# A change to a kernel

A Trainium2 kernel in Tile. Each change is traced through the code before it is run; then its result is given, and at the end why.

## The inputs

From the reference program:

~~~python
D_MODEL = 1024
BATCH = 1
SEQ = 1024
DEPTH = 2
DEC_BATCH = 8
DEC_SEQ = 1
PAST_LEN = 1024
PAGE_SIZE = 128
N_MIXERS = 2
N_GLA_LAYERS = (DEPTH + 1) // 2
N_SWA_LAYERS = DEPTH // 2
D_FF = 4 * D_MODEL
NORM_EPS = 1e-6
GLA_HEADS = 4
GLA_DK = D_MODEL // 2
GLA_DV = D_MODEL
GLA_DK_HEAD = GLA_DK // GLA_HEADS
GLA_DV_HEAD = GLA_DV // GLA_HEADS
GLA_GATE_RANK = 16
GLA_TAU = 16.0
GLA_CHUNK = 64
GLA_IN = 2 * GLA_DK + 2 * GLA_DV + GLA_GATE_RANK
SWA_HEAD_DIM = 64
SWA_HEADS = D_MODEL // SWA_HEAD_DIM
SWA_KV_HEADS = 4
SWA_GROUP = SWA_HEADS // SWA_KV_HEADS
SWA_WINDOW = 128
SWA_BLOCK = 128
SWA_QKV = (SWA_HEADS + 2 * SWA_KV_HEADS) * SWA_HEAD_DIM
ROPE_THETA = 500000.0
ROPE_DIM = SWA_HEAD_DIM // 4
kernel_name = 'hybrid_gla_swa_sink_decoder_step'
_drawn_inputs = setup_inputs
def setup_inputs(seed: int = 0) -> dict:
    key = jax.random.key(seed)
    ks = jax.random.split(key, 24)
    f32 = jnp.float32
    def nrm(k, shape, scale):
        return jax.random.normal(k, shape, f32) * scale
    def gains(k, n, d):
        return 1.0 + 0.05 * jax.random.normal(k, (n, d), f32)
    win_buf = min(SWA_WINDOW, PAST_LEN)
    return {
        'x_prompt': nrm(ks[0], (BATCH, SEQ, D_MODEL), 1.0),
        'x_sample': nrm(ks[1], (DEC_BATCH, DEC_SEQ, D_MODEL), 1.0),
        'state_gla': nrm(ks[2], (N_GLA_LAYERS, DEC_BATCH, GLA_HEADS, GLA_DK_HEAD, GLA_DV_HEAD), 0.5),
        'cache_swa_k': nrm(ks[3], (N_SWA_LAYERS, DEC_BATCH, win_buf, SWA_KV_HEADS, SWA_HEAD_DIM), 1.0),
        'cache_swa_v': nrm(ks[4], (N_SWA_LAYERS, DEC_BATCH, win_buf, SWA_KV_HEADS, SWA_HEAD_DIM), 1.0),
        'gla_w_in': nrm(ks[5], (N_GLA_LAYERS, D_MODEL, GLA_IN), D_MODEL ** -0.5),
        'gla_w_gate2': nrm(ks[6], (N_GLA_LAYERS, GLA_GATE_RANK, GLA_DK), GLA_GATE_RANK ** -0.5),
        'gla_b_gate': nrm(ks[7], (N_GLA_LAYERS, GLA_DK), 0.1),
        'gla_g_head': gains(ks[8], N_GLA_LAYERS, GLA_DV_HEAD),
        'gla_w_out': nrm(ks[9], (N_GLA_LAYERS, GLA_DV, D_MODEL), GLA_DV ** -0.5),
        'swa_w_qkv': nrm(ks[10], (N_SWA_LAYERS, D_MODEL, SWA_QKV), D_MODEL ** -0.5),
        'swa_b_qkv': nrm(ks[11], (N_SWA_LAYERS, SWA_QKV), 0.02),
        'swa_sinks': nrm(ks[12], (N_SWA_LAYERS, SWA_HEADS), 1.0),
        'swa_w_out': nrm(ks[13], (N_SWA_LAYERS, SWA_HEADS * SWA_HEAD_DIM, D_MODEL), (SWA_HEADS * SWA_HEAD_DIM) ** -0.5),
        'swa_b_out': nrm(ks[14], (N_SWA_LAYERS, D_MODEL), 0.02),
        'norm_mix_pre': gains(ks[15], DEPTH, D_MODEL),
        'norm_mix_post': gains(ks[16], DEPTH, D_MODEL),
        'norm_ffn_pre': gains(ks[17], DEPTH, D_MODEL),
        'norm_ffn_post': gains(ks[18], DEPTH, D_MODEL),
        'ffn_w_up': nrm(ks[19], (DEPTH, D_MODEL, D_FF), D_MODEL ** -0.5),
        'ffn_w_down': nrm(ks[20], (DEPTH, D_FF, D_MODEL), D_FF ** -0.5),
    }
def setup_inputs(seed=0):
    import zlib
    import numpy as np
    out = dict(_drawn_inputs(seed))
    spreads = {}
    factors = {'swa_sinks': 5.59}
    for name, (base, spread) in spreads.items():
        noise = np.random.default_rng([zlib.crc32(name.encode()), seed]).standard_normal(out[name].shape)
        drawn = base * np.exp(spread * noise) if base else spread * noise
        out[name] = __import__('jax').numpy.asarray(drawn.astype(out[name].dtype))
    for name, factor in factors.items():
        out[name] = (out[name] * factor).astype(out[name].dtype)
    return out
~~~

## The kernel

This version passes the check below. Parts that the changes do not touch are left out, as marked.

~~~python
from collections import deque
from contextlib import ExitStack
from types import SimpleNamespace
import numpy as np
import concourse.bass as bass
import concourse.tile as tile
from concourse import mybir
from concourse.masks import make_identity
from concourse._compat import with_exitstack
F32 = mybir.dt.float32
F32R = mybir.dt.float32r
AF = mybir.ActivationFunctionType
ALU = mybir.AluOpType
AX = mybir.AxisListType
PSUM = bass.MemoryType.PSUM
DRAM = bass.MemoryType.DRAM
P = 128
D = 1024
KT = D // P
DFF = 4096
EPS = 1e-6
NS = 8
NEG = -1e30
GH = 4
DV = 256
RANK = 16
HD = 64
HB = 4
RING = 5
WB = 4
PB = 4
PT = 2
WS = 3
# ... lines 34 to 45 left out
SS = 0.4
SA = 1.0
SB = 1.1
SLB = 1.5
Y1 = 0.35
YR = 1.0
YS = 3.5
YP = 5.0
YN = 2.3
YG = 5.3
YD = 5.0
PACE = 4.75
# ... lines 58 to 67 left out
):
    nc = tc.nc
    A = SimpleNamespace(i=0, b0=0, nb=4, ns=NS, N=520, chunks=[(0, 256), (256, 264)])
    B = SimpleNamespace(i=1, b0=4, nb=4, ns=0, N=512, chunks=[(0, 512)])
    NMAX = 520
    TB = 512
    def r(ap):
        return ap.bitcast(F32)
    const = ctx.enter_context(tc.tile_pool(name="const", bufs=1))
    wpool = ctx.enter_context(tc.tile_pool(name="wpool", bufs=2))
    apool = ctx.enter_context(tc.tile_pool(name="apool", bufs=1))
    npool = ctx.enter_context(tc.tile_pool(name="npool", bufs=1))
    ps_lin = ctx.enter_context(tc.tile_pool(name="ps_lin", bufs=3, space=PSUM))
    ps_aux = ctx.enter_context(tc.tile_pool(name="ps_aux", bufs=5, space=PSUM))
    dpool = ctx.enter_context(tc.tile_pool(name="dpool", bufs=1, space=DRAM))
    def aux(shape, name):
        return ps_aux.tile(shape, F32, tag="aux", name=name)
    nc.scalar.preload_act_table_set("natural_log_exp_and_others")
    ident = const.tile([P, P], F32, name="ident")
    make_identity(nc, ident)
    ones = const.tile([P, P], F32, name="ones")
    nc.gpsimd.memset(ones, 1.0)
    ones_r = const.tile([P, P], F32R, name="ones_r")
    nc.scalar.copy(out=ones_r, in_=ones)
    eps_t = const.tile([P, 1], F32, name="eps_t")
    nc.gpsimd.memset(eps_t, EPS)
    def load_cols(src, n, name):
        t = const.tile([P, n], F32, name=name)
        nc.gpsimd.dma_start(out=t, in_=src.rearrange("(k p) -> p k", p=P),
                            allow_slow_non_contiguous=True)
        return t
    def halved(t, n, name):
        o = const.tile([P, n], F32, name=name)
        tc.keep_in_program_order(nc.vector.tensor_scalar_mul(o, t, -0.5))
        return o
    g8 = const.tile([KT, P], F32, name="g8")
    nc.scalar.dma_start(out=g8, in_=n_mix_pre[0].rearrange("(k p) -> k p", p=P))
    g1 = const.tile([P, KT], F32, name="g1")
# ... lines 106 to 108 left out
    xs = [dpool.tile([P, KT, g.N], F32, name=f"xs{g.i}") for g in (A, B)]
    gains = {}
    bg_t = gh_t = bqkv_t = bo_t = bq8 = None
    def load_params():
# ... lines 113 to 122 left out
        bq8 = const.tile([P, 8], F32, name="bq8")
        pinned(nc.vector.tensor_scalar_mul(bq8, bqkv_t[:, 0:8], 0.125))
    bg = deque()
    class Task:
        def __init__(self, gen, scale):
            self.gen, self.scale, self.done = gen, scale, False
        def step(self):
            try:
                return next(self.gen) * self.scale
            except StopIteration:
                self.done = True
                return 0.0
    def add(gen, scale=1.0):
        t = Task(gen, scale)
        bg.append(t)
        return t
    def after(jobs, gen, scale=1.0):
        t = Task(gen, scale)
        return jobs[:-1] + [lambda: jobs[-1](post=lambda: bg.append(t))], t
    credit = [0.0]
    def tick(us):
        credit[0] += us
        while bg and credit[0] > 0:
            credit[0] -= bg[0].step()
            if bg[0].done:
                bg.popleft()
        if not bg:
            credit[0] = 0.0
    def need(*tasks):
        for t in tasks:
            while not t.done:
                t.step()
            if t in bg:
                bg.remove(t)
    pending = []
    def pinned(ins, pin=True):
        return tc.keep_in_program_order(ins) if pin else ins
    def fetch_w(st, w, row, col0, m):
        nc.sync.dma_start(out=st[:, :, :m],
                          in_=w[row:row + 512, col0:col0 + m].rearrange("(k p) m -> p k m", p=P))
    def prep(w, row0, kt, col0, m, dst=None, pin=False, sts=None, between=(), eng=None):
        parts = []
        n = kt // 4
        if sts is None and between:
            sts = [wpool.tile([P, 4, P], F32, tag="wst", name="wst", bufs=WS) for _ in range(n)]
            for hf, st in enumerate(sts):
                fetch_w(st, w, row0 + hf * 512, col0, m)
        for hf in range(n):
            if sts is None:
                st = wpool.tile([P, 4, P], F32, tag="wst", name="wst", bufs=WS)
# ... lines 173 to 175 left out
            if dst is None:
                wh = wpool.tile([P, 4, P], F32R, tag="wh", name="wh", bufs=WB)
                wl = wpool.tile([P, 4, P], F32R, tag="wl", name="wl", bufs=WB)
            else:
                wh, wl = dst
            pinned(nc.scalar.copy(out=wh[:, :, :m], in_=st[:, :, :m]), pin)
            pinned((eng or nc.vector).tensor_tensor(out=wl[:, :, :m], in0=st[:, :, :m], in1=r(wh[:, :, :m]),
                                                    op=ALU.subtract), pin)
            parts.append((wh, wl))
# ... lines 185 to 187 left out
    def mms(parts, kt, m, x, chunks, evac):
        xh, xl = x() if callable(x) else x
        for c0, n in chunks:
            ps = ps_lin.tile([P, 512], F32, tag="lin", name="psl")
            o = ps[:m, :n]
            for k in range(kt):
                wh, wl = parts[k // 4]
                nc.tensor.matmul(o, lhsT=wh[:, k % 4, :m], rhs=xh[:, k, c0:c0 + n],
                                 start=(k == 0), stop=False)
                nc.tensor.matmul(o, lhsT=wh[:, k % 4, :m], rhs=xl[:, k, c0:c0 + n],
                                 start=False, stop=False)
                nc.tensor.matmul(o, lhsT=wl[:, k % 4, :m], rhs=xh[:, k, c0:c0 + n],
                                 start=False, stop=(k == kt - 1))
            evac(o, c0, n)
    def fetch_z(w, col0):
        st = wpool.tile([P, 4, P], F32, tag="wst", name="wst", bufs=WS)
        st = st.rearrange("p a b -> p (a b)")[:, :KT * RANK].rearrange("p (k m) -> p k m", m=RANK)
        nc.sync.dma_start(out=st, in_=w[:, col0:col0 + RANK].rearrange("(k p) m -> p k m", p=P))
        return st
    def prep_z(st, pin=False):
        wz = gp.tile([P, KT, 2 * RANK], F32R, tag="wz", name="wz", bufs=1)
        wh, wl = wz[:, :, :RANK], wz[:, :, RANK:]
        pinned(nc.scalar.copy(out=wh, in_=st), pin)
        pinned(nc.vector.tensor_tensor(out=wl, in0=st, in1=r(wh), op=ALU.subtract), pin)
        return wz
    def mms_z(wz, x, chunks, evac):
        xh, xl = x() if callable(x) else x
        for c0, n in chunks:
            ps = ps_lin.tile([P, 512], F32, tag="lin", name="psz")
            for k in range(KT):
                hi = (ps[:2 * RANK, :n], wz[:, k, :], xh)
                lo = (ps[:RANK, :n], wz[:, k, :RANK], xl)
                for i, (o, w, xx) in enumerate((hi, lo) if k < KT - 1 else (lo, hi)):
                    nc.tensor.matmul(o, lhsT=w, rhs=xx[:, k, c0:c0 + n],
                                     start=(k == 0 and i == 0), stop=(k == KT - 1 and i == 1))
            evac(ps[:2 * RANK, :n], c0, n)
# ... lines 224 to 237 left out
    def run_pending():
        while pending:
            run_one()
    def lin(w, row0, col0, x, g, evac, m=P, kt=KT, needs=(), pre=None, post=None, chunks=None,
            parts=None):
        while pending and sum(j.kt // 4 for j in pending) + last_run[0] + kt // 4 > WB:
            run_one()
        if parts is None:
            parts = prep_z(fetch_z(w, col0)) if m == RANK else prep(w, row0, kt, col0, m)
        pending.append(SimpleNamespace(parts=parts, kt=kt, m=m, x=x, chunks=chunks or g.chunks, evac=evac,
                                       needs=needs, pre=pre, post=post))
    def new_xn(g):
        h = apool.tile([P, KT, g.N], F32R, tag=f"xh{g.i}", name=f"xh{g.i}")
        l = apool.tile([P, KT, g.N], F32R, tag=f"xl{g.i}", name=f"xl{g.i}")
        return h, l
    def new_big(g, name):
        return apool.tile([P, KT, g.N], F32, tag=f"big{g.i}", name=f"{name}{g.i}")
    def split(h, l, src):
        nc.scalar.copy(out=h, in_=src)
        nc.vector.tensor_tensor(out=l, in0=src, in1=r(h), op=ALU.subtract)
    def nt(n, name):
        return npool.tile([P, NMAX], F32, tag="nt", name=name, bufs=3)[:, :n]
    def rstd_gen(src, ntile, chunks, N, dim, box):
        acc = npool.tile([P, NMAX], F32, tag="nacc", name="nacc", bufs=1)[:, :N]
# ... lines 262 to 269 left out
        ah = npool.tile([P, NMAX], F32R, tag="nrs", name="nah", bufs=1)[:, :N]
        al = npool.tile([P, NMAX], F32R, tag="nt", name="nal", bufs=3)[:, :N]
        split(ah, al, acc)
        yield YS
        rs = npool.tile([P, NMAX], F32, tag="nrs", name="nrs", bufs=1)[:, :N]
# ... lines 275 to 288 left out
    def pre_norm(src, g, gain, h, l):
        box = []
        yield from rstd_gen(src, KT, g.chunks, g.N, D, box)
        rs = box[0]
        for k in range(KT):
            t = nt(g.N, "nxn")
            nc.vector.scalar_tensor_tensor(out=t, in0=src[:, k, :], scalar=gain[:, k:k + 1],
                                           in1=rs, op0=ALU.mult, op1=ALU.mult)
            split(h[:, k, :], l[:, k, :], t)
            yield YN
    def post_norm(y, g, gain, residual):
        box = []
        yield from rstd_gen(y, KT, g.chunks, g.N, D, box)
        rs = box[0]
        for k in range(KT):
            nc.vector.scalar_tensor_tensor(out=y[:, k, :], in0=y[:, k, :], scalar=gain[:, k:k + 1],
                                           in1=rs, op0=ALU.mult, op1=ALU.mult)
            residual(k)
            yield YN
    def from_scratch(y, g):
        def add_x(k):
            xt = nt(g.N, "nx")
            nc.scalar.dma_start(out=xt, in_=xs[g.i][:, k, :])
            nc.vector.tensor_tensor(out=y[:, k, :], in0=y[:, k, :], in1=xt, op=ALU.add)
        return add_x
    def from_input(y, g):
        def add_x(k):
            xt = npool.tile([P, 4, P], F32, tag="nt", name="nxi", bufs=3)
            nc.scalar.dma_start(out=xt, in_=x_prompt[0, g.b0 * P:(g.b0 + 4) * P, k * P:(k + 1) * P].rearrange(
                "(n p) d -> p n d", p=P))
            pt = aux([P, 4, P], "pxi")
            for n in range(4):
                nc.tensor.transpose(pt[:, n, :], xt[:, n, :], ident)
            o = y[:, k, :TB].rearrange("p (n t) -> p n t", t=P)
            nc.vector.tensor_tensor(out=o, in0=o, in1=pt, op=ALU.add)
        return add_x
    def norms(g, gpost, gpre, box, residual=from_scratch):
        y = g.y
        yield from post_norm(y, g, gpost, residual(y, g))
        nc.gpsimd.dma_start(out=xs[g.i], in_=y)
        h, l = new_xn(g)
        box.append((h, l))
        yield from pre_norm(y, g, gpre, h, l)
    gla_stack = ExitStack()
    gp = gla_stack.enter_context(tc.tile_pool(name="gla", bufs=1))
    reset = gp.tile([P, 4, P], F32, name="reset")
    nc.gpsimd.memset(reset, 1.0)
    nc.gpsimd.memset(reset[:, :, 0:1], 0.0)
    att_sb = gp.tile([P, 4, P], F32, name="att_sb")
    nc.gpsimd.memset(att_sb, 0.0)
    cm = gp.tile([P, P], F32, name="cm")
    nc.gpsimd.dma_start(out=cm, in_=cmask)
    scr = new_big(B, "scr").rearrange("p k n -> p (k n)")
    rsA, xsm, zt = scr[:, 0:NMAX], scr[:, NMAX:NMAX + 128], scr[:, NMAX + 128:NMAX + 392]
    xtk = [scr[:, D:2 * D], scr[:, 3 * D:4 * D]]
    A.rt = const.tile([P, 5], F32, name="rtA")
    carry = gp.tile([P, GH, DV], F32, name="carry")
    k3 = gp.tile([72, NS, P], F32R, name="k3")
    km = scr[:NS, 2 * D:3 * D].rearrange("p (b d) -> p b d", b=NS)
    v3 = gp.tile([72, DV], F32R, name="v3")
    qm = gp.tile([P, NS, 2 * NS], F32R, name="qm")
    fold = gp.tile([2 * NS, NS], F32, name="fold")
# ... lines 351 to 355 left out
    QS = float(P) ** -0.5
    wg3 = gp.tile([96, 512], F32R, name="wg3")
    def load_gate():
        wgs = gp.tile([96, 512], F32, tag="osb", name="wgs", bufs=1)
        for i in range(6):
            nc.gpsimd.dma_start(out=wgs[i * RANK:(i + 1) * RANK, :], in_=w_gate2[0])
        pinned(nc.scalar.copy(out=wg3, in_=wgs))
        pinned(nc.vector.tensor_tensor(out=wg3[64:96], in0=wgs[64:96], in1=r(wg3[64:96]), op=ALU.subtract))
    def factors(ss, n, y):
        ms, u = ss[:, 3:3 + n], ss[:, 6:6 + n]
        nc.vector.tensor_scalar(out=ms, in0=ss[:, 0:n], scalar1=1.0 / D, scalar2=EPS, op0=ALU.mult, op1=ALU.add)
        nc.scalar.activation(out=y, in_=ms, func=AF.Ln)
        nc.scalar.activation(out=y, in_=y, func=AF.Exp, scale=-0.5)
        nc.vector.tensor_tensor(out=u, in0=y, in1=ms, op=ALU.mult)
        nc.vector.tensor_tensor(out=u, in0=u, in1=y, op=ALU.mult)
        nc.vector.tensor_scalar(out=u, in0=u, scalar1=-0.5, scalar2=1.5, op0=ALU.mult, op1=ALU.add)
        nc.vector.tensor_tensor(out=y, in0=y, in1=u, op=ALU.mult)
    def squares(ss, i, tile, rows=P):
        jk = gp.tile([P, D], F32, tag="Sp", name="xsq", bufs=1)
        return nc.scalar.activation(out=jk[:rows], in_=tile[:rows], func=AF.Square, accum_out=ss[:rows, i:i + 1])
    def turn_pair(k, tiles, h, l, c0, pin):
        pt = aux([P, 2, 256], "xT")
        for i in range(2):
            for q in range(2):
                nc.tensor.transpose(pt[:, q, i * P:(i + 1) * P], tiles[i][:, (k + q) * P:(k + q + 1) * P], ident)
        for q in range(2):
            hk, lk, g_ = h[:, k + q, c0:c0 + 256], l[:, k + q, c0:c0 + 256], g1[:, k + q:k + q + 1]
            pinned(nc.scalar.activation(out=hk, in_=pt[:, q, :], func=AF.Copy, scale=g_), pin)
            pinned(nc.vector.scalar_tensor_tensor(out=lk, in0=pt[:, q, :], scalar=g_, in1=r(hk),
                                                  op0=ALU.mult, op1=ALU.subtract), pin)
        return pt
    def fetch(g, n, tile):
        row = (g.b0 + n) * P
        nc.sync.dma_start(out=tile, in_=x_prompt[0, row:row + P, :])
    def load_a(h, l, pair, tiles):
        c0 = pair * 256
        ns = NS if pair == 1 else 0
        n = 3 if ns else 2
        ss = gp.tile([P, 9], F32, tag="xss", name="xss", bufs=4)
        if ns:
            nc.gpsimd.memset(ss, 1.0)
            pt = aux([P, KT, NS], "xTs")
            for k in range(KT):
                nc.tensor.transpose(pt[:, k, :], tiles[2][:NS, k * P:(k + 1) * P], ident[:NS, :NS])
            t = xsm[:, 0:KT * NS].rearrange("p (k s) -> p k s", s=NS)
            u = xsm[:, KT * NS:2 * KT * NS].rearrange("p (k s) -> p k s", s=NS)
            nc.vector.tensor_copy(out=u, in_=pt)
            nc.gpsimd.dma_start(out=xs[0][:, :, TB:TB + NS], in_=u)
            nc.vector.tensor_tensor(out=t, in0=u, in1=g1.unsqueeze(2).to_broadcast([P, KT, NS]), op=ALU.mult)
            split(h[:, :, TB:TB + NS], l[:, :, TB:TB + NS], t)
        prs = aux([P, 512], "prs")
        squares(ss, 0, tiles[0])
        raw = []
        for k in range(0, KT, 2):
            raw.append(turn_pair(k, tiles, h, l, c0, True))
            yield
        pinned(squares(ss, 1, tiles[1]))
        if ns:
            pinned(squares(ss, 2, tiles[2], NS))
        y = A.rt[:, 2 * pair:2 * pair + n]
        factors(ss, n, y)
        N = 256 + ns
        dg = nt(N, "dg")
        for i in range(2):
            nc.vector.tensor_scalar_mul(dg[:, i * P:(i + 1) * P], ident, y[:, i:i + 1])
        nc.tensor.matmul(prs[:, :256], lhsT=ones, rhs=dg[:, :256], start=True, stop=True)
        if ns:
            nc.vector.tensor_scalar_mul(dg[:NS, 256:N], ident[:NS, :NS], y[:NS, 2:3])
            nc.tensor.matmul(prs[:, 256:N], lhsT=ones[:NS], rhs=dg[:NS, 256:N], start=True, stop=True)
        nc.scalar.copy(out=rsA[:, c0:c0 + N], in_=prs[:, :N])
        for k, pt in zip(range(0, KT, 2), raw):
            t = gp.tile([P, NMAX], F32, tag="qd" if k < 4 else "ki", name="xr", bufs=2)
            t = t[:, :512].rearrange("p (k t) -> p k t", t=256)
            pinned(nc.scalar.copy(out=t, in_=pt))
            nc.scalar.dma_start(out=xs[0][:, k:k + 2, c0:c0 + 256], in_=t)
    def load_b():
        h, l = new_xn(B)
        xB.append((h, l))
        for pair in range(2):
            ss = gp.tile([P, 9], F32, tag="xss", name="xss", bufs=4)
            for i in range(2):
                fetch(B, 2 * pair + i, xtk[i])
            yield YD
            for i in range(2):
                squares(ss, i, xtk[i])
            y = const.tile([P, 2], F32, name=f"rtB{pair}")
            factors(ss, 2, y)
            yield YD
            for i in range(2):
                nc.scalar.activation(out=xtk[i], in_=xtk[i], func=AF.Copy, scale=y[:, i:i + 1])
                yield YN
            for k in range(0, KT, 2):
                turn_pair(k, xtk, h, l, pair * 256, False)
                yield YN
    def gla_part1(g, x, needs, early=None):
        cell = {}
        def pre_z():
            g.z3 = gp.tile([96, NMAX], F32R, tag="z3", name="z3", bufs=1)
            g.gate = {}
        def ev_z(ps, c0, n):
            z = g.z3[:, c0:c0 + n]
            if g.rs is not None:
                t = zt[:2 * RANK, :n]
                nc.vector.tensor_tensor(out=t, in0=ps, in1=g.rs[:2 * RANK, c0:c0 + n], op=ALU.mult)
                ps = t
            nc.scalar.copy(out=z[0:32], in_=ps)
            nc.scalar.copy(out=z[64:96], in_=ps)
            nc.vector.tensor_tensor(out=z[32:64], in0=ps, in1=r(z[0:32]), op=ALU.subtract)
        def pre_r():
            if early is None:
                g.sr = new_big(g, "sr")
            cell["gate"] = gla_gate(g, 0)
            next(cell["gate"])
        def silu():
            for hf in range(2):
                v = g.sr[:, 4 * hf:4 * hf + 4, :]
                nc.scalar.activation(out=v, in_=v, func=AF.Silu)
            tc.keep_in_program_order(nc.scalar.preload_act_table_set("natural_log_exp_and_others"))
        hooks = {3: lambda: next(cell["gate"], None), 7: silu}
        def ev_r(t):
            def f(ps, c0, n):
                o = g.sr[:, t, c0:c0 + n]
                if g.rs is None:
                    nc.scalar.copy(out=o, in_=ps)
                else:
                    pinned(nc.vector.tensor_tensor(out=o, in0=ps, in1=g.rs[:, c0:c0 + n], op=ALU.mult),
                           t == 0 and c0 == 0)
            return f
        t0 = 0
        if early is None:
            lin(w_in[0], 0, 3072, x, g, ev_z, m=RANK, needs=needs, pre=pre_z)
        else:
            t0 = 2
            pre_z()
            tiles = [x0[:, n * D:(n + 1) * D] for n in range(4)] + [xtk[1]]
            h, l = new_xn(A)
            early.append((h, l))
            for n in range(2):
                fetch(A, n, tiles[n])
            first = load_a(h, l, 0, tiles[:2])
            w0 = prep(w_in[0], 0, KT, 2048, P, pin=True, between=[lambda: (next(first), next(first))])
            sts = [xtk[0][:, i * 512:i * 512 + 512].rearrange("p (k m) -> p k m", m=P) for i in range(2)]
            for st, row in zip(sts, (0, 512)):
                fetch_w(st, w_in[0], row, 2048 + P, P)
            st = fetch_z(w_in[0], 3072)
            for n in range(2, 4):
                fetch(A, n, tiles[n])
            nc.sync.dma_start(out=tiles[4][:NS], in_=x_sample[:, 0, :])
            next(first)
            next(first)
            w1 = prep(w_in[0], 0, KT, 2048 + P, P, pin=True, sts=sts, eng=nc.gpsimd)
            for _ in first:
                pass
            wz = prep_z(st, True)
            second = load_a(h, l, 1, tiles[2:])
            g.sr = new_big(g, "sr")
            for i, c in enumerate(g.chunks):
                mms(w0, KT, P, x, [c], ev_r(0))
                mms(w1, KT, P, x, [c], ev_r(1))
                if i == 0:
                    for _ in second:
                        pass
                mms_z(wz, x, [c], ev_z)
            load_gate()
            load_params()
            tick(14.0)
        for t in range(t0, 8):
            lin(w_in[0], 0, 2048 + t * P, x, g, ev_r(t), pre=pre_r if t == t0 else None, post=hooks.get(t))
    def gla_gate(g, hd):
        ta = gp.tile([P, NMAX], F32, tag="ta", name="ta")
        la = gp.tile([P, NMAX], F32, tag="la", name="la")
        b = bg_t[:, hd:hd + 1]
        for c0, n in g.chunks:
            pt = aux([P, 512], "pgate")
            nc.tensor.matmul(pt[:, :n], lhsT=wg3[:, hd * P:(hd + 1) * P], rhs=g.z3[:, c0:c0 + n],
                             start=True, stop=True)
            nc.scalar.activation(out=ta[:, c0:c0 + n], in_=pt[:, :n], func=AF.Abs, bias=b)
            nc.vector.tensor_scalar(out=la[:, c0:c0 + n], in0=pt[:, :n], scalar1=b, scalar2=0.0,
                                    op0=ALU.add, op1=ALU.min)
        N = g.N
        nc.scalar.activation(out=ta[:, :N], in_=ta[:, :N], func=AF.Exp, scale=-1.0)
        nc.scalar.activation(out=ta[:, :N], in_=ta[:, :N], func=AF.Ln, bias=1.0)
        nc.vector.tensor_tensor(out=la[:, :N], in0=la[:, :N], in1=ta[:, :N], op=ALU.subtract)
        yield 0
        nc.vector.tensor_tensor_scan(out=ta[:, :TB], data0=reset.rearrange("p b t -> p (b t)"),
                                     data1=la[:, :TB], initial=0.0, op0=ALU.mult, op1=ALU.add)
        cum = ta[:, :TB].rearrange("p (b t) -> p b t", t=P)
        mid = gp.tile([P, 4], F32, tag="mid", name="mid")
        nc.vector.tensor_copy(out=mid, in_=cum[:, :, 63])
        nc.vector.tensor_tensor(out=cum, in0=cum, in1=mid.unsqueeze(2).to_broadcast([P, 4, P]), op=ALU.subtract)
        av = gp.tile([P, 5 + NS], F32, tag="av", name="av", bufs=3)
        nc.vector.tensor_tensor(out=av[:, 0:3], in0=cum[:, 0:3, 127], in1=mid[:, 1:4], op=ALU.add)
        nc.vector.tensor_copy(out=av[:, 3:4], in_=cum[:, 3, 127:128])
        nc.vector.tensor_copy(out=av[:, 4:5], in_=mid[:, 0:1])
        na = 5
        if g.ns:
            nc.vector.tensor_copy(out=av[:, 5:5 + NS], in_=la[:, TB:TB + NS])
            na = 5 + NS
        nc.scalar.activation(out=av[:, :na], in_=av[:, :na], func=AF.Exp, scale=1.0 / 16)
        eq = gp.tile([P, NMAX], F32, tag="eq", name="eq", bufs=2)
        ek = gp.tile([P, NMAX], F32, tag="ek", name="ek", bufs=2)
        if g.ns:
            nc.gpsimd.memset(eq[:, TB:TB + NS], 1.0)
# ... lines 559 to 565 left out
    def gla_head(g, hd, x):
        cell = {}
        def pre():
            cell["qd"] = gp.tile([P, NMAX], F32, tag="qd", name="qd", bufs=2)
            cell["ki"] = gp.tile([P, NMAX], F32, tag="ki", name="ki", bufs=2)
            cell["vT"] = gp.tile([P, 2, NMAX], F32, tag="vT", name="vT")
            if hd + 1 < GH:
                cell["gate"] = gla_gate(g, hd + 1)
        def step():
            if hd + 1 < GH:
                next(cell["gate"], None)
        def ev_q(ps, c0, n):
            nc.vector.scalar_tensor_tensor(out=cell["qd"][:, c0:c0 + n], in0=ps, scalar=QS,
                                           in1=g.gate[hd][0][:, c0:c0 + n], op0=ALU.mult, op1=ALU.mult)
        def ev_k(ps, c0, n):
            nc.vector.tensor_tensor(out=cell["ki"][:, c0:c0 + n], in0=ps, in1=g.gate[hd][1][:, c0:c0 + n],
                                    op=ALU.mult)
        def ev_v(t):
            return lambda ps, c0, n: nc.scalar.copy(out=cell["vT"][:, t, c0:c0 + n], in_=ps)
        def post():
            g.inner.append(add(gla_inner(g, hd, cell["qd"], cell["ki"], cell["vT"], g.gate[hd][2])))
# ... lines 587 to 590 left out
    def gla_inner(g, hd, qd, ki, vT, av):
        N = g.N
        s0s = []
        def load_s():
            b2 = len(s0s)
            s0 = gp.tile([P, 2, DV], F32, tag="s0", name="s0", bufs=4)
            d = nc.scalar.dma_start(out=s0, in_=state_gla[0, 2 * b2:2 * b2 + 2, hd].rearrange("b p v -> p b v"))
            if hd == 0:
                tc.keep_in_program_order(d)
            s0s.append(s0)
# ... lines 601 to 603 left out
        ktok = gp.tile([P, 4, P], F32, tag="ktok", name="ktok")
        pt = aux([P, 4, P], "pkt")
# ... lines 606 to 608 left out
        vtok = gp.tile([P, 4, DV], F32, tag="vtok", name="vtok")
# ... lines 610 to 627 left out
        if g.ns:
            kst = gp.tile([NS, P], F32, tag="kst", name="kst")
            vst = gp.tile([2 * NS, DV], F32, tag="vst", name="vst")[:NS]
# ... lines 631 to 637 left out
        Sp = gp.tile([P, 4, DV], F32, tag="Sp", name="Sp")
# ... lines 639 to 642 left out
        for b2 in range(2):
# ... lines 644 to 647 left out
            for i in range(2):
                n = 2 * b2 + i
                tmp = gp.tile([P, DV], F32, tag="stmp", name="stmp", bufs=2)
# ... lines 651 to 667 left out
        osb = gp.tile([P, 2, NMAX], F32, tag="osb", name="osb", bufs=1)
# ... lines 669 to 676 left out
        if g.ns:
            pso = aux([2 * NS, DV], "pso")
            parts = []
            def mm_s(b):
                sh, sl = parts[b]
                hi, lo = (pso, qm[:, b, :], sh), (pso[:NS], qm[:, b, :NS], sl)
                for j, (o, q, st) in enumerate((lo, hi) if b == NS - 1 else (hi, lo)):
                    nc.tensor.matmul(o, lhsT=q, rhs=st, start=(b == 0 and j == 0), stop=(b == NS - 1 and j == 1))
            for b2 in range(4):
# ... lines 686 to 689 left out
                for i in range(2):
# ... lines 691 to 695 left out
                    parts.append([gp.tile([P, DV], F32R, tag=t, name=t, bufs=3) for t in ("sh", "sl")])
# ... lines 697 to 701 left out
            so = gp.tile([2 * NS, DV], F32, tag="vst", name="so")
# ... lines 703 to 718 left out
    def gla_split(g, box):
        h, l = new_xn(g)
        box.append((h, l))
        for k in range(KT):
            split(h[:, k, :], l[:, k, :], g.sr[:, k, :])
            if k % 2:
                yield 2.6
    def out_proj(g, w, box, needs, bias=None):
        def pre():
            g.y = new_big(g, "y")
        def ev(t):
            def f(ps, c0, n):
                if bias is None:
                    nc.scalar.copy(out=g.y[:, t, c0:c0 + n], in_=ps)
                else:
                    nc.scalar.activation(out=g.y[:, t, c0:c0 + n], in_=ps, func=AF.Identity, bias=bias[:, t:t + 1])
            return f
# ... lines 736 to 738 left out
    def ffn(g, l, box, needs, hp, last=None, first=None, spare=None):
        jobs, ups, downs = [], [], []
        nblk = DFF // (HB * P)
        def pre():
            g.y = new_big(g, "yf")
        for hb in range(nblk):
            hh = []
            def up(t, hb, hh):
                def pre_u():
                    if hb == 0 and t == 0:
                        if first is not None:
                            first()
                        pre()
                    hh.append((hp.tile([P, NMAX], F32R, tag="hh", name="hh", bufs=RING),
                               hp.tile([P, NMAX], F32R, tag="hl", name="hl", bufs=RING)))
                def ev(ps, c0, n):
                    h1, h2 = hh[t]
                    rl = hp.tile([P, 512], F32, tag="rl", name="rl", bufs=1)[:, :n]
                    nc.scalar.activation(out=rl, in_=ps, func=AF.Relu)
                    nc.scalar.activation(out=rl, in_=rl, func=AF.Square)
                    split(h1[:, c0:c0 + n], h2[:, c0:c0 + n], rl)
                return lambda **kw: lin(w_up[l], 0, (hb * HB + t) * P, lambda: box[-1], g, ev, pre=pre_u,
                                        needs=needs if hb == 0 and t == 0 else (), **kw)
            def down(t, hb, hh):
                def ev(ps, c0, n):
                    o = g.y[:, t, c0:c0 + n]
                    if hb == 0:
                        nc.scalar.copy(out=o, in_=ps)
                    else:
                        nc.vector.tensor_tensor(out=o, in0=o, in1=ps, op=ALU.add)
                return lambda **kw: lin(w_down[l], hb * HB * P, t * P,
                                        lambda: (_Stack([a for a, _ in hh]), _Stack([b for _, b in hh])),
                                        g, ev, kt=HB, **kw)
# ... lines 772 to 775 left out
                def half(t, h, j, row0):
                    if h == 0:
                        kept.append(prep(w_down[l], row0, HB, t * P, P, spare(t)))
                    j(parts=kept[t], post=lambda: last(t, h), chunks=[(h * 256, 256)])
# ... lines 780 to 787 left out
    def swa_setup(sp):
        S = SimpleNamespace()
        S.mask = sp.tile([P, 2 * P], F32, name="smask")
        nc.gpsimd.dma_start(out=S.mask, in_=smask)
        S.sink = sp.tile([P, 16], F32, name="sink")
        nc.gpsimd.dma_start(out=S.sink, in_=sinks[0:1, :].broadcast_to([P, 16]))
        S.sinkr = sp.tile([P, 1], F32, name="sinkr")
# ... lines 795 to 797 left out
        S.kprev = dpool.tile([P, 2, P], F32, name="kprev")
        S.vprev = dpool.tile([P, 256], F32, name="vprev")
        return S
    def g25(sp, name, dt=F32):
        return sp.tile([P, 640], dt, tag="g25", name=name, bufs=4)
    def swa_qkv(S, sp, g, box, needs):
        N = g.N
        W = w_qkv[0]
        def pre():
# ... lines 807 to 813 left out
            g.kr = sp.tile([P, 2, P + NMAX], F32, tag="kr", name="kr")
            g.vtok = sp.tile([P, 5, 256], F32, tag="vtok", name="vtok")
            if g.i == 1:
                nc.gpsimd.dma_start(out=g.kr[:, :, 0:P], in_=S.kprev)
                nc.gpsimd.dma_start(out=g.vtok[:, 0, :], in_=S.vprev)
            g.q = new_big(g, "q")
            if g.ns:
                g.vsm = sp.tile([P, 2, NS], F32, name="vsm")
        def rope(t):
            q = S.qsw[S.qi % 2]
            S.qi += 1
            for hh in range(2):
                o = hh * HD
                nc.scalar.dma_start(out=q[o:o + 8, :N], in_=t[o + 8:o + 16, :N])
                nc.scalar.dma_start(out=q[o + 8:o + 16, :N], in_=t[o:o + 8, :N])
            nc.gpsimd.tensor_tensor(out=q[:, :N], in0=q[:, :N], in1=S.sin[:, :N], op=ALU.mult)
            nc.vector.tensor_tensor(out=t[:, :N], in0=t[:, :N], in1=S.cos[:, :N], op=ALU.mult)
            nc.vector.tensor_tensor(out=t[:, :N], in0=t[:, :N], in1=q[:, :N], op=ALU.add)
        def kjob(m):
            def ev(ps, c0, n):
                nc.scalar.activation(out=g.kr[:, m, P + c0:P + c0 + n], in_=ps, func=AF.Identity,
                                     bias=bqkv_t[:, 8 + m:9 + m])
            return lambda: lin(W, 0, 1024 + m * P, lambda: box[-1], g, ev,
                               needs=needs if m == 0 else (), pre=pre if m == 0 else None,
                               post=lambda: rope(g.kr[:, m, P:]))
        def vjob(m):
            cell = {}
            def pre_v():
                cell["v"] = sp.tile([P, NMAX], F32, tag="pb", name="vT", bufs=PB)
            def ev(ps, c0, n):
                nc.scalar.activation(out=cell["v"][:, c0:c0 + n], in_=ps, func=AF.Identity, bias=bqkv_t[:, 10 + m:11 + m])
# ... lines 845 to 859 left out
        def qjob(m):
            def ev(ps, c0, n):
                nc.scalar.activation(out=g.q[:, m, c0:c0 + n], in_=ps, func=AF.Identity, scale=0.125,
                                     bias=bq8[:, m:m + 1])
            def post():
                rope(g.q[:, m, :])
                if m == 7:
                    g.o = new_xn(g)
                    if g.ns:
                        g.att.append(add(swa_samples(S, sp, g), SS))
                    g.att.append(add(swa_attention(S, sp, g), SA if g.ns else SB))
            return lambda: lin(W, 0, m * P, lambda: box[-1], g, ev, post=post)
        g.att = []
        return [kjob(0), kjob(1), vjob(0), vjob(1)] + [qjob(m) for m in range(8)]
    def swa_cache_out(sp, g):
        nc.gpsimd.dma_start(out=vp_o[0, 0].rearrange("s k d -> s (k d)"), in_=g.vtok[:, 4, :])
        pt = aux([P, 2, P], "pko")
        for m in range(2):
            nc.tensor.transpose(pt[:, m, :], g.kr[:, m, P + 384:P + 512], ident)
        ko = sp.tile([P, 256], F32, tag="pb", name="ko", bufs=PB)
        nc.vector.tensor_copy(out=ko, in_=pt.rearrange("p m d -> p (m d)"))
        nc.gpsimd.dma_start(out=kp_o[0, 0].rearrange("s k d -> s (k d)"), in_=ko)
        yield 1.0
    def swa_attention(S, sp, g):
# ... lines 884 to 888 left out
        def prep_k(j):
            a, b_ = (up, dn) if j % 2 == 0 else (dn, up)
            src = g.kr[a, j // 2, lo:640]
            kh, kl = g25(sp, "kh", F32R), g25(sp, "kl", F32R)
            nc.scalar.copy(out=kh[a, lo:], in_=src)
            nc.scalar.copy(out=kh[b_, lo:], in_=src)
            nc.vector.tensor_tensor(out=kl[a, lo:], in0=src, in1=r(kh[a, lo:]), op=ALU.subtract)
            nc.vector.tensor_tensor(out=kl[b_, lo:], in0=src, in1=r(kh[a, lo:]), op=ALU.subtract)
            keys[j] = kh, kl
        def prep_v(j):
            vv = sp.tile([P, 5, P], F32R, tag="vv", name="vv", bufs=1)
            vs = g.vtok[:, n0:5, j * HD:(j + 1) * HD]
            nc.scalar.copy(out=vv[:, n0:5, up], in_=vs)
            nc.vector.tensor_tensor(out=vv[:, n0:5, dn], in0=vs, in1=r(vv[:, n0:5, up]), op=ALU.subtract)
            vals[j] = vv
        def queries(u):
            u.first = g.i == 0 and u.n == 0
            u.k0 = P if u.first else 0
            u.cs = slice(u.n * P, (u.n + 1) * P)
            u.qs = qs = sp.tile([P, 2, 2, P], F32R, tag="qs", name="qs", bufs=2)
            q = g.q[:, 2 * u.j:2 * u.j + 2, u.cs]
            nc.scalar.copy(out=qs[up, 0], in_=q[up])
            nc.scalar.copy(out=qs[dn, 1], in_=q[dn])
            nc.vector.tensor_tensor(out=qs[dn, 0], in0=q[up], in1=r(qs[up, 0]), op=ALU.subtract)
            nc.vector.tensor_tensor(out=qs[up, 1], in0=q[dn], in1=r(qs[dn, 1]), op=ALU.subtract)
        def softmax(u):
# ... lines 915 to 917 left out
            for m in range(2):
# ... lines 919 to 923 left out
                pb = sp.tile([P, 2, 256], F32, tag="pb", name="pb", bufs=PB)
                st = sp.tile([P, 8], F32, tag="st", name="st", bufs=4)
                mx = sp.tile([P, 2], F32, tag="mx", name="mx", bufs=4)
# ... lines 927 to 943 left out
        def turn(u):
            u.pt = {}
            for kk in ((1,) if u.first else (0, 1)):
                pt = aux([P, 2, 2, P], "ppt")
                for i in range(2):
                    for m in range(2):
                        nc.tensor.transpose(pt[:, i, m, :], u.p[m][:, i, kk * P:(kk + 1) * P], ident)
                ph = sp.tile([P, 2, 2, P], F32R, tag="ph", name="ph", bufs=PT)
                pl = sp.tile([P, 2, 2, P], F32R, tag="pl", name="pl", bufs=PT)
                split(ph, pl, pt)
                u.pt[kk] = ph, pl
        def values(u):
# ... lines 956 to 961 left out
            of = sp.tile([P, 2, P], F32, tag="of", name="of")
            ot = sp.tile([P, 2, P], F32, tag="ot", name="ot")
# ... lines 964 to 984 left out
    def swa_samples(S, sp, g):
        def tmp(shape, name):
            return sp.tile(shape, F32, tag="sm", name=name, bufs=5)
# ... lines 988 to 996 left out
        ksm = sp.tile([P, 2, NS], F32, name="ksm")
        nc.vector.tensor_copy(out=ksm, in_=g.kr[:, :, P + TB:P + TB + NS])
        for t, o, cache in ((ksm, ks_o, cache_k), (g.vsm, vs_o, cache_v)):
# ... lines 1000 to 1004 left out
            row = sp.tile([NS, 256], F32, tag="pb", name="srow", bufs=PB)
# ... lines 1006 to 1009 left out
        def turn_k(b):
            kc = sp.tile([P, 256], F32, tag="kc", name="kc", bufs=2)
            nc.scalar.dma_start(out=kc, in_=cache_k[0, b].rearrange("s k d -> s (k d)"))
            pt = aux([P, 2, P], "pkc")
            for m in range(2):
                nc.tensor.transpose(pt[:, m, :], kc[:, m * P:(m + 1) * P], ident)
            kT = sp.tile([P, 2, P], F32, tag="kT", name="kT", bufs=2)
            nc.scalar.copy(out=kT, in_=pt)
            kTs.append(kT)
# ... lines 1019 to 1034 left out
        def load_v(b):
            vc = sp.tile([P, 256], F32, tag="kc", name="vc", bufs=2)
            nc.scalar.dma_start(out=vc, in_=cache_v[0, b].rearrange("s k d -> s (k d)"))
            vcs.append(vc)
# ... lines 1039 to 1045 left out
        pr = sp.tile([P, P + 1], F32, name="pr")
        nc.vector.tensor_copy(out=pr[:, 0:P], in_=pn[:, 0, :])
        nc.vector.tensor_copy(out=pr[:, P:P + 1], in_=pn[:, 1, 0:1])
        mx = sp.tile([P, 1], F32, name="smx")
        st = sp.tile([P, 4], F32, name="sst")
# ... lines 1051 to 1091 left out
    def store_y(y, g, n, rows, c):
        for hf in range(2):
# ... lines 1094 to 1096 left out
            t = npool.tile([P, NMAX], F32, tag="nt", name="ytok", bufs=3)[:, :512]
# ... lines 1098 to 1108 left out
        c0, N = chunks[0][0], sum(n for _, n in chunks)
# ... lines 1110 to 1124 left out
    class Tail:
        def __init__(self, g, sp):
            self.g, self.sp, self.prev = g, sp, None
        def residual(self):
            self.x = apool.tile([P, 4, D], F32, tag="big0", name="xtail")
            for k in range(KT):
                xt = nt(TB, "nxt")
                nc.scalar.dma_start(out=xt, in_=xs[self.g.i][:, k, :])
                yield 5.3
                pt = aux([P, 4, P], "pxt")
                for n in range(4):
                    nc.tensor.transpose(pt[:, n, :], xt[:, n * P:(n + 1) * P], ident)
                nc.scalar.copy(out=self.x[:, :, k * P:(k + 1) * P], in_=pt)
        def spare(self, t):
            sp = self.sp
            if t == 0:
                self.wh = apool.tile([P, KT, A.N], F32R, tag="xl0", name="whs")
                self.wl = [sp.tile([P, 640], F32R, tag="g25", name=f"wl{i}", bufs=4)[:, :512] for i in range(4)]
                kr = sp.tile([P, 2, P + NMAX], F32R, tag="kr", name="wlk")
                vt = sp.tile([P, 5, 256], F32R, tag="vtok", name="wlv").rearrange("p n d -> p (n d)")
                self.wl += [kr[:, 0, :512], kr[:, 1, :512], vt[:, :512], vt[:, 512:1024]]
            return tuple(w.rearrange("p (k m) -> p k m", m=P) for w in (self.wh[:, t, :512], self.wl[t]))
        def turn(self):
            k, h, yg = self.prev
            pt = aux([P, 2, P], "pyt")
            for n in range(2):
                nc.tensor.transpose(pt[:, n, :], yg[:, n * P:(n + 1) * P], ident)
            nc.scalar.copy(out=self.y[:, 2 * h:2 * h + 2, k * P:(k + 1) * P], in_=pt)
        def tile(self, k, h):
            g = self.g
            c = slice(h * 256, h * 256 + 256)
            if k == 0:
                if h == 0:
                    self.y = apool.tile([P, 4, D], F32, tag="xh0", name="ytail")
                    self.acc = npool.tile([P, NMAX], F32, tag="nacc", name="nacc", bufs=1)
                else:
                    self.left = self.finish()
            elif h == 1 and k % 2 == 0:
                self.left.pop(0)()
            y, acc = g.y[:, k, c], self.acc[:, c]
            if k == 0:
                nc.scalar.activation(out=acc, in_=y, func=AF.Square)
            else:
                sq = nt(256, "nsq")
                nc.scalar.activation(out=sq, in_=y, func=AF.Square)
                nc.vector.tensor_tensor(out=acc, in0=acc, in1=sq, op=ALU.add)
            yg = self.sp.tile([P, NMAX], F32, tag="pb", name="yg", bufs=PB)[:, :256]
            nc.scalar.activation(out=yg, in_=y, func=AF.Copy, scale=gains["fpost", 1][:, k:k + 1])
            if k > 0:
                self.turn()
            self.prev = k, h, yg
        def finish(self):
            g, h = self.g, self.prev[1]
            pt = aux([P, 2], "ptl")
            for n in range(2):
                c = (2 * h + n) * P
                nc.tensor.matmul(pt[:, n:n + 1], lhsT=self.acc[:, c:c + P], rhs=ones[:, 0:1],
                                 start=True, stop=True)
            self.turn()
            ms = const.tile([P, 2], F32, name=f"tms{h}")
            y = const.tile([P, 2], F32, name=f"trs{h}")
            nc.vector.tensor_scalar(out=ms, in0=pt, scalar1=1.0 / D, scalar2=EPS, op0=ALU.mult, op1=ALU.add)
            nc.scalar.activation(out=y, in_=pt, func=AF.Ln, bias=eps_t, scale=1.0 / D)
            nc.scalar.activation(out=y, in_=y, func=AF.Exp, scale=-0.5)
            nc.vector.tensor_tensor(out=ms, in0=ms, in1=y, op=ALU.mult)
            nc.vector.tensor_tensor(out=ms, in0=ms, in1=y, op=ALU.mult)
            nc.vector.scalar_tensor_tensor(out=y, in0=ms, scalar=-3.0, in1=y, op0=ALU.add, op1=ALU.mult)
            return [lambda n=n, hf=hf: self.store(h, n, hf, y) for n in range(2) for hf in range(2)]
        def store(self, h, n, hf, rs):
            nn = 2 * h + n
            row = (self.g.b0 + nn) * P
            c = slice(hf * 512, hf * 512 + 512)
            nc.vector.scalar_tensor_tensor(out=self.x[:, nn, c], in0=self.y[:, nn, c], scalar=rs[:, n:n + 1],
                                           in1=self.x[:, nn, c], op0=ALU.mult, op1=ALU.add)
            (nc.sync, nc.scalar)[hf].dma_start(out=y_prompt[0, row:row + P, c], in_=self.x[:, nn, c])
    xA, xB, oA, oB = [], [], [], []
    A.inner, B.inner = [], []
    x0 = new_big(A, "x0").rearrange("p k n -> p (k n)")
    A.rs, B.rs = rsA, None
    tB = add(load_b(), SLB)
    for g, box, ts in ((A, xA, []), (B, xB, [tB])):
        x = (lambda box=box: box[-1])
        gla_part1(g, x, ts, xA if g is A else None)
        for hd in range(GH):
            gla_head(g, hd, x)
        run_pending()
        if g is A:
            tSA = add(gla_split(A, oA))
    def run(jobs):
        for j in jobs:
            j()
    jobs, nA = after(out_proj(A, w_out[0], lambda: oA[-1], A.inner + [tSA]),
                     norms(A, gains["mpost", 0], gains["fpre", 0], xA), S0)
    run(jobs)
    run_pending()
    tSB = add(gla_split(B, oB))
    run(out_proj(B, w_out[0], lambda: oB[-1], B.inner + [tSB]))
    run_pending()
    need(nA)
    gla_stack.close()
    nB = add(norms(B, gains["mpost", 0], gains["fpre", 0], xB, from_input), S1)
    sp = ctx.enter_context(tc.tile_pool(name="mid", bufs=1))
    hp = sp
    S = swa_setup(sp)
    jobs, nA = after(ffn(A, 0, xA, [nA], hp), norms(A, gains["fpost", 0], gains["mpre", 1], xA), S2)
    run(jobs)
    f, nB = after(ffn(B, 0, xB, [nB], hp), norms(B, gains["fpost", 0], gains["mpre", 1], xB), S3)
    i1, i2 = I1A, len(f) - I2A
    run(f[:i1])
    run(swa_qkv(S, sp, A, xA, [nA]))
    run(f[i1:i2])
    jobs, nA = after(out_proj(A, w_o[0], lambda: A.o, A.att, bo_t), norms(A, gains["mpost", 1], gains["fpre", 1], xA), S4)
    run(jobs)
    run(f[i2:])
    f, nA = after(ffn(A, 1, xA, [nA], hp), final(A, A.chunks), S6)
    i1, i2 = I1B, len(f) - I2B
    run(f[:i1])
    run(swa_qkv(S, sp, B, xB, [nB]))
    run(f[i1:i2])
    jobs, nB = after(out_proj(B, w_o[0], lambda: B.o, B.att, bo_t), norms(B, gains["mpost", 1], gains["fpre", 1], xB), S5)
    run(jobs)
    run(f[i2:])
    tail = Tail(B, sp)
    tail_x = Task(tail.residual(), S7)
    run(ffn(B, 1, xB, [nB], hp, last=tail.tile, first=lambda: bg.append(tail_x), spare=tail.spare))
# ... lines 1250 to 1255 left out
    def __init__(self, tiles):
        self.tiles = tiles
    def __getitem__(self, key):
        p, k, c = key
        return self.tiles[k][p, c]
# ... lines 1261 to 1281 left out
_INS = ['x_prompt', 'x_sample', 'state_gla', 'cache_swa_k', 'cache_swa_v',
# ... lines 1283 to 1285 left out
_CONSTS = ['cos_a', 'sin_a', 'cos_b', 'sin_b', 'smask', 'cmask']
_OUTS = [((1, 1024, 1024), 'float32'), ((8, 1, 1024), 'float32'),
# ... lines 1288 to 1290 left out
def kernel(**inputs):
# ... lines 1292 to 1295 left out
    for name in _INS:
        a = np.ascontiguousarray(inputs[name])
        arrays[f"in_{name}_dram"] = a
        args.append(nc.dram_tensor(f"in_{name}_dram", a.shape, mybir.dt.from_np(a.dtype), kind="ExternalInput").ap())
    for name, a in zip(_CONSTS, _tables()):
        arrays[f"const_{name}_dram"] = a
        args.append(nc.dram_tensor(f"const_{name}_dram", a.shape, mybir.dt.from_np(a.dtype), kind="ExternalInput").ap())
    for i, (shape, dtype) in enumerate(_OUTS):
        dt = mybir.dt.from_np(np.dtype(dtype))
        args.append(nc.dram_tensor(f"out_{i}_dram", shape, dt, kind="ExternalOutput").ap())
# ... lines 1306 to 1310 left out
~~~

## The check

Each version is built for the chip and then run in the instruction-level simulator with its race detector on. The run must end, and the outputs must be finite and agree with the reference within bounds. A version can fail by a data race, a semaphore race, a deadlock, NaN or inf, wrong values, a read of memory that it has not written, or a refusal by the build. The simulator fills memory that was never written with NaN and refuses most reads of bytes that still belong to an earlier tile. Tile gives a tile its slot at its first write; tiles of one tag take their slots in the order in which the code first writes them, while other ready work may be reordered; a deadlock over slots is found when the kernel is built. The race detector takes semaphore waits and drains, with what follows from them, as order. Queue order serves between TensorE's matmuls and transposes, except in the row-tile case below; on another engine it does not order a compute instruction's write after an earlier compute instruction's read, whatever the distance. It also counts as data races, when nothing orders them, two engines on one PSUM bank and 32-partition quadrant, reads included; two matmuls from different row tiles of one tiling mode into one bank and quadrant; and two Pool instructions in which different Q7 cores both read or both write the same 16 partitions, the cores being counted from each operand's start partition. A wait on an engine's compute instruction covers its earlier compute instructions. Most reads of SBUF or PSUM bytes last written under another tensor's name are refused, padding included.

## Change 1, to the kernel above

~~~diff
--- before.py
+++ after.py
@@ -399,7 +399,7 @@
                 nc.tensor.transpose(pt[:, k, :], tiles[2][:NS, k * P:(k + 1) * P], ident[:NS, :NS])
             t = xsm[:, 0:KT * NS].rearrange("p (k s) -> p k s", s=NS)
             u = xsm[:, KT * NS:2 * KT * NS].rearrange("p (k s) -> p k s", s=NS)
-            nc.vector.tensor_copy(out=u, in_=pt)
+            pinned(nc.vector.tensor_copy(out=u, in_=pt))
             nc.gpsimd.dma_start(out=xs[0][:, :, TB:TB + NS], in_=u)
             nc.vector.tensor_tensor(out=t, in0=u, in1=g1.unsqueeze(2).to_broadcast([P, KT, NS]), op=ALU.mult)
             split(h[:, :, TB:TB + NS], l[:, :, TB:TB + NS], t)
@@ -511,6 +511,8 @@
             g.sr = new_big(g, "sr")
             for i, c in enumerate(g.chunks):
                 mms(w0, KT, P, x, [c], ev_r(0))
+                if i == 0:
+                    next(second)
                 mms(w1, KT, P, x, [c], ev_r(1))
                 if i == 0:
                     for _ in second:
@@ -1199,7 +1201,7 @@
             (nc.sync, nc.scalar)[hf].dma_start(out=y_prompt[0, row:row + P, c], in_=self.x[:, nn, c])
     xA, xB, oA, oB = [], [], [], []
     A.inner, B.inner = [], []
-    x0 = new_big(A, "x0").rearrange("p k n -> p (k n)")
+    x0 = apool.tile([P, KT, B.N], F32, tag="xl1", name="x0").rearrange("p k n -> p (k n)")
     A.rs, B.rs = rsA, None
     tB = add(load_b(), SLB)
     for g, box, ts in ((A, xA, []), (B, xB, [tB])):
~~~

### Trace

1. The hunks.
- Hunk 1: the VectorE copy `u <- pt` in `load_a` is pinned. PSUM tile `xTs` (tag `aux`), `u` in `scr` (tag `big1`).
- Hunk 2: `next(second)` is traced between `mms(w0…)` and `mms(w1…)` of chunk 0. It moves up the sample block, `prs`, `squares(ss, 0, …)` and `turn_pair(0, …)`. Tags `aux`, `xss`, `Sp`.
- Hunk 3: `x0` moves from tag `big0`, [128, 8, 520], to tag `xl1`, [128, 8, 512] F32, in `apool` (bufs=1).

2. Hunk 3, bounds and space. The flat length is 4096. `tiles` takes `x0[:, n * D:(n + 1) * D]` for n = 0..3, ending at 4096. Size is 16384 bytes a partition, equal to `xl1` from `new_xn(B)`. `big0` keeps its 16640 bytes through `sr`. No growth.

3. Are all bytes of `x0` written under that name? `fetch(A, n, tiles[n])` fills tiles 0..3 over 128 rows. `tiles[4]` is `xtk[1]`, in `scr`. All reads are covered.

4. Does the single `xl1` slot form a cycle? `add(load_b(), SLB)` only queues the generator; `new_xn(B)` runs at the first `tick`. The first printed one is `tick(14.0)`, after `second` is drained. `run_one` is left out, and `pending` is empty until then. So `x0` is written first. Its last readers are the transposes of `turn_pair(6, …)` and `squares(ss, 1, …)` in `second`. B's `l` is first written in `load_b`'s `turn_pair` and feeds only B's matmuls. The readers of `x0` need nothing from B, so the slot is released.

5. What went with `big0`? Before, `ev_r(0)` could not write `g.sr` until `x0` was released by `second`. Now `sr` is the first tile of `big0`, and the pinned `ev_r(0)` at `c0 == 0` needs only its `psl` and `rsA[:, 0:256]`, written at the end of `first`. One wait is removed, which loosens slots.

6. The `aux` count (5 slots) for `first`. Written in order: four `xT`, then `prs`, which gets its slot at the late matmul. The `xT` tiles stay live until `pinned(nc.scalar.copy(out=t, in_=pt))`. That is 5 live, and it fits. Those copies take `qd`, `qd`, `ki`, `ki` with bufs=2; their releases need only the following DMAs.

7. The `aux` count for `second`. `xTs` needs a slot from `first`: `prs` is freed by the `rsA` copy, the `xT` tiles by their copies, all traced earlier and independent of `second`. `xTs` is freed by `u <- pt`. Then `xT` k = 0, 2, 4, 6 and `prs` make 5. `xTs` must be gone before `prs`; its copy waits only on its eight transposes and on earlier pinned work.

8. Can the pins close a cycle? The Trainium skill does not say what `keep_in_program_order` orders; the strictest reading is full program order, so that is walked.
- `mms(w0)` chunk 0: needs `h, l[:, :, 0:256]` from `first`, `lin` slot 1; `ev_r(0)` follows.
- `next(second)`: `xTs` transposes need the `x_sample` DMA into `xtk[1]`, traced earlier. Then the copy, `t`, `split` into columns 512:520, `squares` on `Sp` (freed by earlier squares), and `turn_pair(0)` into columns 256:512.
- `mms(w1)`: `w1` holds the third and fourth of WB = 4 `wh`/`wl` slots, already written from `xtk[0]`. `lin` slot 2.
- The rest of `second`, `mms_z`, then chunk (256, 264).
Each instruction depends only on earlier-traced ones, and each slot wanted is free or released by earlier-traced readers. The strict order runs through.

9. Does `mms(w1)` meet the moved writes? It reads `xh[:, k, 0:256]`; the moved writes go to 256:512 (k = 0, 1) and 512:520. Disjoint. In `scr`: `rsA` 0:520, `xsm` 520:648, `zt` 648:912, `xtk[0]` 1024:2048, `xtk[1]` 3072:4096. `ev_r(1)` reads `rsA[:, 0:256]`, apart from `t` and `u`.

10. Generator count. `second` yields four times; one is consumed by `next`, and `for _ in second` takes three and the tail. Chunk 1 still follows the write of `rsA[:, 256:520]`. Values are unchanged.

11. PSUM banks. The Trainium skill, "PSUM — Partial Sum Buffer", states that two engines on one bank and quadrant collide, reads included. `xTs` is written by TensorE and read by one VectorE copy; live tiles have separate banks, and `psl` lies in another pool. No operand or engine changes.

12. Weighing. No certain fault appears. The riskiest new access is B's F32R `l` taking the slot of `x0`: `load_b` writes `l[:, k + q, c0:c0 + 256]` for both pairs and all eight k, covering 512 columns before B's matmuls, which sit behind `needs=[tB]`. The remaining risk is a scheduler deadlock from pin semantics with `aux` full. The version should pass.

Verdict before the run: it passes the check (chance of passing: 77 in 100).

### Result

The version passed the check. It also gave the right result on a Trainium2 chip.

## Why change 1 passed

A near version deadlocked:

~~~text
DeadlockException: Deadlock detected!
Tile wh_520 (needed by I-522, InstTensorCopy from kernel.py::181) is waiting for a slot of tag 'wh' (without tag= or offset=, a tile's tag is its name) of pool 'wpool' (bufs=4); all of that tag's slots are held by wh_128, wh_154, wh_183, wh_187.
Tile sr0_220 (needed by I-300, InstTensorTensor from kernel.py::481) is waiting for a slot of tag 'big0' of pool 'apool' (bufs=1); all of that tag's slots are held by x00_118.
Tile eq_1608 (needed by I-1610, InstMemset from kernel.py::560) is waiting for a slot of tag 'eq' (without tag= or offset=, a tile's tag is its name) of pool 'gla' (bufs=2); all of that tag's slots are held by eq_1209, eq_671.
[cut]
~~~

From that version to this one:

~~~diff
--- before.py
+++ after.py
@@ -1202,5 +1202,5 @@
     xA, xB, oA, oB = [], [], [], []
     A.inner, B.inner = [], []
-    x0 = new_big(A, "x0").rearrange("p k n -> p (k n)")
+    x0 = apool.tile([P, KT, B.N], F32, tag="xl1", name="x0").rearrange("p k n -> p (k n)")
     A.rs, B.rs = rsA, None
     tB = add(load_b(), SLB)
~~~

The place at risk is the pinned `ev_r(0)` at `c0 == 0`, a VectorE `tensor_tensor` that is the first write of `g.sr`, tag `big0`, in `apool` with bufs=1. The added `next(second)` traces the newly pinned `nc.vector.tensor_copy(out=u, in_=pt)` and the pinned work of `turn_pair(0, …)` directly after it, ahead of `mms(w1, …)`; before the change they also came after it, but behind `mms(w1, …)`.

In the near version `x0 = new_big(A, "x0")` holds that slot. The message shows `sr0_220`, needed by I-300, waiting for `big0`, held by `x00_118`. `x0` is released only after its readers in `second`, the `turn_pair` transposes and `squares`. Some of these likely wait on pinned instructions queued behind I-300; the message is cut and prints neither the cycle nor any `aux` line, and by the counts of steps 6 and 7 `xTs` and four `xT` just fit the 5 `aux` slots. The `wh` line likely follows from it: `w0` and `w1` hold all WB = 4 slots until chunk (256, 264), which needs `second` finished.

The earlier passing kernel also had `x0` in `big0`, but without the pin on `u` and the early `next(second)`; that this protected it is likely, the two hunks apart being not run.

The deciding rule comes from the message and the code: a one-slot tag passes on only when its holder is released. The line `apool.tile([P, KT, B.N], F32, tag="xl1", name="x0")` leaves `big0` free for `sr`. The next `xl1` tile, B's `l`, is first written in `load_b`, and no reader of `x0` depends on it.

The trace in hindsight. Steps 4, 5 and 8 decided it: step 5 named the wait of `g.sr` for the `big0` slot of `x0` that the near version's message shows, and step 4 cleared the `xl1` slot. Step 5 did not state that the added pin and the earlier `next(second)` likely make that wait fatal. Step 8 rested on an assumed reading of `keep_in_program_order`, and step 4 on the left-out `run_one` not being reached. The result settles the doubt of step 12: the pins with `aux` full do not deadlock the build.

To carry over. When a change pins instructions or traces a generator's work earlier, list each pinned instruction that first writes a tile of a bufs=1 tag, and check that the slot's holder has no reader traced after it that can queue behind the pin.
